# Reordered projection stream and prologue of the hybrid attention kernel, with the compression stages moved to other PSUM banks

A Trainium2 kernel in Tile, reviewed for correctness before it was run.

## The reference

~~~python
import math
import jax, jax.numpy as jnp
from jax import lax
import numpy as np
D_MODEL = 1024
BATCH = 1
SEQ = 512
DEPTH = 1
N_HEADS = 8
HEAD_DIM = 64
N_KV_HEADS = 2
GQA_REP = N_HEADS // N_KV_HEADS
D_ATTN = N_HEADS * HEAD_DIM
D_KV = N_KV_HEADS * HEAD_DIM
D_CONV = D_MODEL - D_ATTN
N_CONV_GROUPS = 8
CONV_K = 3
D_MIX = D_ATTN + D_CONV
CMP_BLOCK = 32
CMP_STRIDE = 16
CMP_HIDDEN = 2 * HEAD_DIM
SEL_BLOCK = 64
N_SEL = 16
WINDOW = 512
Q_BLOCK = 128
N_BUCKETS = 32
MAX_DISTANCE = 128
EPS = 1e-6
NEG = -1e30
FORCE_SCORE = 1e3
IN_SPLITS = (D_ATTN, 6 * D_KV, 3 * N_HEADS, D_ATTN, D_CONV, D_CONV, D_CONV, D_CONV)
IN_COLS = sum(IN_SPLITS)
kernel_name = "hymba_nsa_shortconv_hybrid"
def rms_norm(x, w):
    xf = x.astype(jnp.float32)
    y = xf * lax.rsqrt(jnp.mean(xf * xf, axis=-1, keepdims=True) + EPS)
    return (y * w.astype(jnp.float32)).astype(x.dtype)
def t5_bucket(dist):
    n = jnp.maximum(dist, 0)
    max_exact = N_BUCKETS // 2
    nf = jnp.maximum(n, 1).astype(jnp.float32)
    large = max_exact + (jnp.log(nf / max_exact) / math.log(MAX_DISTANCE / max_exact)
                         * (N_BUCKETS - max_exact)).astype(jnp.int32)
    large = jnp.minimum(large, N_BUCKETS - 1)
    return jnp.where(n < max_exact, n, large)
def masked_softmax(s, mask):
    s = jnp.where(mask, s, NEG)
    m = jnp.max(s, axis=-1, keepdims=True)
    p = jnp.where(mask, jnp.exp(s - m), 0.0)
    return p / jnp.maximum(jnp.sum(p, axis=-1, keepdims=True), 1e-30)
def compress(kv, w1, w2, pe):
    b, s, g, dk = kv.shape
    n_chunks = s // CMP_STRIDE
    per_block = CMP_BLOCK // CMP_STRIDE
    n_cmp = n_chunks - per_block + 1
    chunks = kv.reshape(b, n_chunks, CMP_STRIDE, g, dk)
    hid = 0.0
    for m in range(per_block):
        lo, hi = m * CMP_STRIDE, (m + 1) * CMP_STRIDE
        seg = chunks[:, m:m + n_cmp] + pe[lo:hi][None, None, :, None, :]
        hid = hid + jnp.einsum('bcjgd,jdh->bgch', seg, w1[lo:hi])
    return jnp.einsum('bgch,hd->bgcd', jax.nn.silu(hid), w2)
def cmp_to_sel_overlap(n_cmp, n_sel):
    start = np.arange(n_cmp) * CMP_STRIDE
    end = start + CMP_BLOCK
    sel_start = np.arange(n_sel) * SEL_BLOCK
    ov = (start[:, None] < sel_start[None, :] + SEL_BLOCK) & (end[:, None] > sel_start[None, :])
    return jnp.asarray(ov.astype(np.float32))
def nsa_mixer(q, k_cmp, v_cmp, k_slc, v_slc, k_win, v_win, gates,
              w_ck1, w_ck2, pe_k, w_cv1, w_cv2, pe_v, rel_bias):
    b, s = q.shape[:2]
    G, R, dk = N_KV_HEADS, GQA_REP, HEAD_DIM
    qh = (q * (HEAD_DIM ** -0.5)).reshape(b, s, G, R, dk)
    kc = compress(k_cmp, w_ck1, w_ck2, pe_k)
    vc = compress(v_cmp, w_cv1, w_cv2, pe_v)
    n_cmp = kc.shape[2]
    n_sel = s // SEL_BLOCK
    k_top = min(N_SEL, n_sel)
    cmp_end = jnp.arange(n_cmp, dtype=jnp.int32) * CMP_STRIDE + CMP_BLOCK - 1
    overlap = cmp_to_sel_overlap(n_cmp, n_sel)
    ks_blocks = k_slc.transpose(0, 2, 1, 3).reshape(b, G, n_sel, SEL_BLOCK, dk)
    vs_blocks = v_slc.transpose(0, 2, 1, 3).reshape(b, G, n_sel, SEL_BLOCK, dk)
    kw = jnp.pad(k_win.transpose(0, 2, 1, 3), ((0, 0), (0, 0), (WINDOW, 0), (0, 0)))
    vw = jnp.pad(v_win.transpose(0, 2, 1, 3), ((0, 0), (0, 0), (WINDOW, 0), (0, 0)))
    tbl_g = rel_bias.reshape(N_BUCKETS, G, R).transpose(1, 0, 2)
    bi = jnp.arange(b)[:, None, None, None]
    gi = jnp.arange(G)[None, :, None, None]
    sel_ids = jnp.arange(n_sel, dtype=jnp.int32)
    n_qb = s // Q_BLOCK
    q_blocks = qh.reshape(b, n_qb, Q_BLOCK, G, R, dk).transpose(1, 0, 3, 4, 2, 5)
    g_blocks = gates.reshape(b, n_qb, Q_BLOCK, 3, G, R).transpose(1, 3, 0, 4, 5, 2)
    def head_bias(bucket):
        bias = rel_bias[bucket].astype(jnp.float32)
        return bias.transpose(2, 0, 1).reshape(G, R, bucket.shape[0], bucket.shape[1])
    def block_fn(args):
        qb, gb, i = args
        q0 = i * Q_BLOCK
        t = q0 + jnp.arange(Q_BLOCK, dtype=jnp.int32)
        s_c = jnp.einsum('bgrqd,bgcd->bgrqc', qb, kc).astype(jnp.float32)
        dist_c = t[:, None] - cmp_end[None, :]
        p_c = masked_softmax(s_c + head_bias(t5_bucket(dist_c)), dist_c >= 0)
        o_c = jnp.einsum('bgrqc,bgcd->bgrqd', p_c.astype(vc.dtype), vc)
        imp = jnp.einsum('bgrqc,cn->bgqn', p_c, overlap)
        blk_t = t // SEL_BLOCK
        causal_blk = sel_ids[None, :] <= blk_t[:, None]
        forced = (sel_ids[None, :] == 0) | (sel_ids[None, :] == blk_t[:, None]) | (sel_ids[None, :] == blk_t[:, None] - 1)
        score = jnp.where(forced, FORCE_SCORE, jnp.where(causal_blk, imp, -1.0))
        _, idx = lax.top_k(score, k_top)
        k_g = ks_blocks[bi, gi, idx]
        v_g = vs_blocks[bi, gi, idx].reshape(b, G, Q_BLOCK, k_top * SEL_BLOCK, dk)
        s_s = jnp.einsum('bgrqd,bgqnkd->bgrqnk', qb, k_g).astype(jnp.float32)
        pos_s = idx[..., None] * SEL_BLOCK + jnp.arange(SEL_BLOCK, dtype=jnp.int32)
        dist_s = t[None, None, :, None, None] - pos_s
        bias_s = tbl_g[gi[..., None], t5_bucket(dist_s)].astype(jnp.float32)
        bias_s = bias_s.transpose(0, 1, 5, 2, 3, 4)
        flat = (b, G, R, Q_BLOCK, k_top * SEL_BLOCK)
        mask_s = (dist_s >= 0)[:, :, None].reshape(b, G, 1, Q_BLOCK, k_top * SEL_BLOCK)
        p_s = masked_softmax((s_s + bias_s).reshape(flat), mask_s)
        o_s = jnp.einsum('bgrqm,bgqmd->bgrqd', p_s.astype(v_g.dtype), v_g)
        kw_blk = lax.dynamic_slice_in_dim(kw, q0, WINDOW + Q_BLOCK, axis=2)
        vw_blk = lax.dynamic_slice_in_dim(vw, q0, WINDOW + Q_BLOCK, axis=2)
        pos_w = q0 - WINDOW + jnp.arange(WINDOW + Q_BLOCK, dtype=jnp.int32)
        dist_w = t[:, None] - pos_w[None, :]
        mask_w = (dist_w >= 0) & (dist_w < WINDOW) & (pos_w[None, :] >= 0)
        s_w = jnp.einsum('bgrqd,bgkd->bgrqk', qb, kw_blk).astype(jnp.float32)
        p_w = masked_softmax(s_w + head_bias(t5_bucket(dist_w)), mask_w)
        o_w = jnp.einsum('bgrqk,bgkd->bgrqd', p_w.astype(vw_blk.dtype), vw_blk)
        return gb[0][..., None] * o_c + gb[1][..., None] * o_s + gb[2][..., None] * o_w
    out = lax.map(block_fn, (q_blocks, g_blocks, jnp.arange(n_qb, dtype=jnp.int32)))
    return out.transpose(1, 0, 4, 2, 3, 5).reshape(b, s, D_ATTN)
def short_conv_mixer(h, b_gate, c_gate, conv_w):
    u = c_gate * h
    y = lax.conv_general_dilated(u, conv_w[:, None, :].astype(u.dtype), window_strides=(1,),
                                 padding=[(CONV_K - 1, 0)],
                                 dimension_numbers=('NWC', 'WIO', 'NWC'),
                                 feature_group_count=D_CONV)
    return b_gate * y
def setup_inputs(seed: int = 0) -> dict:
    key = jax.random.key(seed)
    ks = jax.random.split(key, 16)
    f32 = jnp.float32
    nrm = lambda k, shape, scale: jax.random.normal(k, shape, f32) * scale
    return {
        "x": nrm(ks[0], (BATCH, SEQ, D_MODEL), 1.0),
        "norm_w": 1.0 + nrm(ks[1], (DEPTH, D_MODEL), 0.01),
        "w_in": nrm(ks[2], (DEPTH, D_MODEL, IN_COLS), D_MODEL ** -0.5),
        "w_ck1": nrm(ks[3], (DEPTH, CMP_BLOCK, HEAD_DIM, CMP_HIDDEN), (CMP_BLOCK * HEAD_DIM) ** -0.5),
        "w_ck2": nrm(ks[4], (DEPTH, CMP_HIDDEN, HEAD_DIM), CMP_HIDDEN ** -0.5),
        "pe_k": nrm(ks[5], (DEPTH, CMP_BLOCK, HEAD_DIM), 0.02),
        "w_cv1": nrm(ks[6], (DEPTH, CMP_BLOCK, HEAD_DIM, CMP_HIDDEN), (CMP_BLOCK * HEAD_DIM) ** -0.5),
        "w_cv2": nrm(ks[7], (DEPTH, CMP_HIDDEN, HEAD_DIM), CMP_HIDDEN ** -0.5),
        "pe_v": nrm(ks[8], (DEPTH, CMP_BLOCK, HEAD_DIM), 0.02),
        "conv_w": nrm(ks[9], (DEPTH, CONV_K, D_CONV), CONV_K ** -0.5),
        "w_out": nrm(ks[10], (DEPTH, D_MIX, D_MODEL), D_MIX ** -0.5),
        "rel_bias": nrm(ks[11], (N_BUCKETS, N_HEADS), 0.5),
        "final_norm_w": 1.0 + nrm(ks[12], (D_MODEL,), 0.01),
    }
def reference(x, norm_w, w_in, w_ck1, w_ck2, pe_k, w_cv1, w_cv2, pe_v, conv_w, w_out,
              rel_bias, final_norm_w):
    b, s, _ = x.shape
    split_at = [int(c) for c in np.cumsum(IN_SPLITS)[:-1]]
    for l in range(DEPTH):
        h = rms_norm(x, norm_w[l])
        proj = h @ w_in[l]
        q, kv, gate_logits, z_attn, conv_h, conv_b, conv_c, z_conv = jnp.split(proj, split_at, axis=-1)
        k_cmp, v_cmp, k_slc, v_slc, k_win, v_win = [
            a.reshape(b, s, N_KV_HEADS, HEAD_DIM) for a in jnp.split(kv, 6, axis=-1)]
        gates = jax.nn.sigmoid(gate_logits).reshape(b, s, 3, N_HEADS)
        attn = nsa_mixer(q.reshape(b, s, N_HEADS, HEAD_DIM), k_cmp, v_cmp, k_slc, v_slc,
                         k_win, v_win, gates, w_ck1[l], w_ck2[l], pe_k[l],
                         w_cv1[l], w_cv2[l], pe_v[l], rel_bias)
        conv = short_conv_mixer(conv_h, conv_b, conv_c, conv_w[l])
        mixed = jnp.concatenate([attn * jax.nn.silu(z_attn), conv * jax.nn.silu(z_conv)], axis=-1)
        x = x + mixed @ w_out[l]
    return rms_norm(x, final_norm_w)
_drawn_inputs = setup_inputs
def setup_inputs(seed=0):
    import zlib
    import numpy as np
    out = dict(_drawn_inputs(seed))
    spreads = {}
    factors = {'norm_w': 6.722,
     'w_ck1': 21.088,
     'w_ck2': 19.969,
     'pe_k': 64.0,
     'pe_v': 64.0,
     'final_norm_w': 33.346,
     'w_cv1': 6.286,
     'w_cv2': 4.923,
     'rel_bias': 8.0}
    for name, (base, spread) in spreads.items():
        noise = np.random.default_rng([zlib.crc32(name.encode()), seed]).standard_normal(out[name].shape)
        drawn = base * np.exp(spread * noise) if base else spread * noise
        out[name] = __import__('jax').numpy.asarray(drawn.astype(out[name].dtype))
    for name, factor in factors.items():
        out[name] = (out[name] * factor).astype(out[name].dtype)
    return out
~~~

## The kernel before

This version read memory that it had not written, or went out of bounds:

~~~text
RuntimeError: Attempt to read data for sbuf tensor G_138 (id: 31) accessed memory that's uninitialized
~~~

~~~python
import math
from contextlib import ExitStack
import numpy as np
import concourse.bass as bass
import concourse.tile as tile
from concourse import mybir
from concourse._compat import with_exitstack
F32 = mybir.dt.float32
F32R = mybir.dt.float32r
BF16 = mybir.dt.bfloat16
F16 = mybir.dt.float16
AF = mybir.ActivationFunctionType
ALU = mybir.AluOpType
PSUM = bass.MemoryType.PSUM
DRAM = bass.MemoryType.DRAM
S = 512
D = 1024
NH = 8
DH = 64
NC = 31
NB = 32
EPS = 1e-6
NEG = -1e30
SCALE = DH ** -0.5
TOP = 2.0 ** 15
KC, VC, KS, KW = "kc", "vc", "ks", "kw"
START = (VC, KC, KS, KW)
COLS = {KC: (512,), VC: (640,), KS: (768,), KW: (1024,)}
for _j in range(4):
    COLS[f"q{_j}"] = (64 * _j, 256 + 64 * _j)
    COLS[f"za{_j}"] = (1304 + 64 * _j, 1560 + 64 * _j)
    for _n, _c in (("h", 1816), ("b", 2328), ("c", 2840), ("zc", 3352)):
        COLS[f"{_n}{_j}"] = (_c + 128 * _j,)
STREAM = ([f"q{j}" for j in range(4)] + [f"za{j}" for j in range(4)] + [f"zc{j}" for j in range(4)]
          + [f"{n}{j}" for n in "hcb" for j in range(4)])
CH = {c: i for i, c in enumerate(STREAM)}
C_VS, C_VW, C_G = 896, 1152, 1280
OUT_ORDER = (6, 7, 0, 1, 2, 4, 5, 3)
BANKS = {'proj': 2, 'S': 4, 'o': 2}
NP = 6
NW_RING = 4
LATER = (2400, 2400)
WARM = 8
LAG = 1
LAST = 384
Z_POOL = 2
CLO_DVE = (2, 3)
AHEAD = 2
HI_POOL = (3,)
FILL = {3: 7600, 2: 6600, 1: 5800, 0: 6200}
NW = 8
NCST = 237
NCP = 16
VG = 280
VK = ((0, 3), (3, 6), (6, 8))
def _bucket(dist):
    n = np.maximum(dist, 0)
    me = NB // 2
    nf = np.maximum(n, 1).astype(np.float32)
    lg = np.log(nf / np.float32(me)).astype(np.float32)
    large = me + (lg / np.float32(math.log(128 / me)) * np.float32(NB - me)).astype(np.int32)
    return np.where(n < me, n, np.minimum(large, NB - 1))
def _runs():
    col = NB - 1 - _bucket(S - 1 - np.arange(S))
    cut = [0] + [i for i in range(1, S) if col[i] != col[i - 1]] + [S]
    return [(int(col[a]), a, b) for a, b in zip(cut, cut[1:]) if col[a] < NB // 2]
RUNS = _runs()
TC = dict(schedule_with_timeline_sim=True)
SCRATCH = 1024
@with_exitstack
def hybrid_kernel(ctx: ExitStack, tc: tile.TileContext, xt0, xt, x, ws, wt, wv, w1k, w1v, cst, rbr, wo, fnw, out):
    nc = tc.nc
    ctx.enter_context(tc.manual_schedule(engines={mybir.EngineType.PE}))
    one = ctx.enter_context(tc.tile_pool(name="one", bufs=1))
    two = ctx.enter_context(tc.tile_pool(name="two", bufs=2))
    raw = ctx.enter_context(tc.tile_pool(name="raw", bufs=NW_RING))
    whl = ctx.enter_context(tc.tile_pool(name="whl", bufs=NW_RING))
    sm = ctx.enter_context(tc.tile_pool(name="sm", bufs=4))
    pp = ctx.enter_context(tc.tile_pool(name="pp", bufs=2, space=PSUM))
    dr = ctx.enter_context(tc.tile_pool(name="dr", bufs=1, space=DRAM))
    def bank(tag, name):
        return pp.tile([128, 512], F32, tag=tag, name=name, bufs=BANKS[tag])
    def f32(ap):
        return ap.bitcast(F32)
    xts = [one.tile([128, 2 * S + (0 if i else NW)], F32, tag=f"xq{i}", name=f"xt{i}") for i in range(4)]
    nws = xts[0][:, 0:NW]
    wsr = []
    def xk(k):
        o = (k % 2) * S + (0 if k > 1 else NW)
        return xts[k // 2][:, o:o + S]
    rbt = one.tile([NH, NB], F32, tag="tmpa", name="rbt")
    csts = one.tile([128, NCST], F32, name="csts")
    small = one.tile([128, 32], F32, name="small")
    kept = small[:, 0:13]
    pes = csts[:, 0:32].rearrange("p (a j) -> p a j", a=2)
    w2kk, w2vs = csts[:, 32:160], csts[:, 160:224]
    rms, cws = kept[:, 0:1], kept[:, 1:13].rearrange("p (j i) -> p j i", i=3)
    vrd = dr.tile([NCP, NH, 640], F32, name="vrd")
    vr = one.tile([NH, 640], F32, tag="convu", name="vr")
    w1p = [two.tile([128, 16, 128], F32, tag="PT", name=f"w1r{i}") for i in (1, 0)]
    w1p.reverse()
    nc.scalar.dma_start(out=rbt, in_=rbr)
    with tc.manual_schedule(engines={mybir.EngineType.SP}):
        for k in range(8):
            nc.sync.dma_start(out=xts[0][:, 0:NW + S] if k == 0 else xk(k), in_=xt0 if k == 0 else xt[k - 1])
            if k % 2 == 0:
                wsr.append(raw.tile([128, 2, 512], F32, tag="wraw", name=f"wsr{k}"))
            nc.sync.dma_start(out=wsr[-1][:, k % 2], in_=ws[:, k, :])
        nc.sync.dma_start(out=csts, in_=cst)
    sel = one.tile([128, 64], F32, name="sel")
    nc.gpsimd.memset(sel, 0.0)
    for base in (0, -64):
        nc.gpsimd.affine_select(out=sel, in_=sel, compare_op=ALU.not_equal, fill=1.0, base=base,
                                pattern=[[-1, 64]], channel_multiplier=1)
    halfeps = one.tile([128, 2], F32, name="halfeps")
    nhalf, epsb = halfeps[:, 0:1], halfeps[:, 1:2]
    nc.gpsimd.memset(nhalf, -0.5)
    nc.vector.memset(epsb, EPS)
    nc.scalar.activation(sm.tile([128, 1], F32, tag="ss", name="first"), epsb, AF.Abs_reciprocal_sqrt)
    ones = one.tile([128, 128], F32R, name="ones")
    nc.vector.memset(f32(ones), 1.0)
    nc.gpsimd.memset(vr[:, S:640], NEG)
    hhi = two.tile([128, 8, S], F32R, tag="big", name="hhi")
    hlo = two.tile([128, 8, S], F32R, tag="big", name="hlo")
    def sumsq(src, name):
        ss = sm.tile([128, 1], F32, tag="ss", name=f"ss_{name}")
        junk = two.tile([128] + list(src.shape[1:]), BF16, tag="mixf", name=f"sq_{name}")
        nc.scalar.activation(junk, src, AF.Square, scale=1.0 / 32.0, accum_out=ss)
        return ss
    def inv_rms(sa, sb, name):
        ms = sm.tile([128, 1], F32, tag="ms", name=f"ms_{name}", bufs=2)
        nc.vector.tensor_scalar(out=ms, in0=sa, scalar1=sb, scalar2=EPS, op0=ALU.add, op1=ALU.add)
        nc.gpsimd.tensor_tensor(out=ms, in0=ms, in1=nhalf, op=ALU.pow)
        return ms
    KCS = one.tile([128, 2, 32], F32R, name="KCS")
    nc.gpsimd.memset(f32(KCS), 0.0)
    K = one.tile([128, 2, 2, S], F32R, name="K")
    vcs = one.tile([128, 2, DH], F16, name="vcs")
    nc.gpsimd.memset(vcs, 0.0)
    zc = [one.tile([128, 2, S], F32, tag=f"zc{i}", name=f"zc{i}") for i in range(2)]
    G = one.tile([128, 4, 24], F32, name="G")
    V = one.tile([128, 4, 4, 128], F16, name="V")
    vsc = small[:, 13:23]
    vup, vdn = vsc[:, 8:9], vsc[:, 9:10]
    Q = []
    class Task:
        def __init__(self, load, split, mms, ready=lambda: True):
            self.load, self.split, self.mms, self.ready, self.t, self.w = load, split, mms, ready, None, None
    class Stream:
        def __init__(self):
            self.tasks, self.at, self.gen, self.loaded, self.halved = [], 0, None, 0, 0
            self.later = []
        def fetch(self, n):
            while self.loaded < min(n, len(self.tasks)):
                t = self.tasks[self.loaded]
                t.t = t.load() if t.load else None
                self.loaded += 1
        def ahead(self, n=AHEAD):
            while self.halved < min(self.at + n, len(self.tasks)):
                self.fetch(self.halved + 2)
                t = self.tasks[self.halved]
                if not t.ready():
                    return
                t.w = t.split(t.t) if t.split else None
                self.halved += 1
        def step(self):
            while self.at < len(self.tasks):
                if self.gen is None:
                    self.ahead()
                    t = self.tasks[self.at]
                    if self.halved <= self.at:
                        return None
                    self.gen = t.mms(t.w)
                cost = next(self.gen, None)
                if cost is not None:
                    if self.later:
                        self.later[0][0] -= cost
                        if self.later[0][0] <= 0:
                            self.later.pop(0)[1]()
                    return cost
                self.gen = None
                self.at += 1
            return None
        def fill(self, ns):
            while ns > 0:
                cost = self.step()
                if cost is None:
                    return
                ns -= cost
        def run(self, n):
            while self.at < n and self.step() is not None:
                pass
    st = Stream()
    def chunk_task(c, evac):
        def load():
            t = raw.tile([128, 8, 128], F32, tag="wraw", name=f"wraw{c}")
            nc.sync.dma_start(out=t, in_=wt[CH[c]])
            return t
        def split(t):
            hi = whl.tile([128, 8, 128], F32R, tag="whi", name=f"whi{c}")
            lo = whl.tile([128, 8, 128], F32R, tag="wlo", name=f"wlo{c}")
            nc.scalar.copy(hi, t)
            for ks in (slice(0, 4), slice(4, 8)):
                nc.gpsimd.tensor_sub(lo[:, ks], t[:, ks], f32(hi[:, ks]))
            return hi, lo
        def mms(w):
            hi, lo = w
            ps = bank("proj", f"ps{c}")
            for k in range(8):
                nc.tensor.matmul(ps, hi[:, k, :], hhi[:, k, :], start=(k == 0), stop=False)
                yield 216
                nc.tensor.matmul(ps, hi[:, k, :], hlo[:, k, :], start=False, stop=False)
                yield 216
                nc.tensor.matmul(ps, lo[:, k, :], hhi[:, k, :], start=False, stop=(k == 7))
                if k == 7:
                    evac(ps)
                yield 216
        st.tasks.append(Task(load, split, mms))
    def normed(ps):
        nc.vector.tensor_mul(ps, ps, R)
        return ps
    def silu_to(dst, conv=False):
        def evac(ps):
            nc.scalar.activation(dst(), normed(ps), AF.Silu)
            if conv:
                nc.gpsimd.tensor_mul(dst(), dst(), R)
        return evac
    def keys_to(br, ps):
        normed(ps)
        nc.scalar.copy(K[:, 0, br], ps)
        nc.vector.tensor_sub(K[:, 1, br], ps, f32(K[:, 0, br]))
    pv, vf = [], []
    def largest(mx):
        tp = bank("o", "vmt")
        nc.tensor.matmul(tp[0:1, 0:64], mx, sel, start=True, stop=True)
        m1 = sm.tile([1, 1], F32, tag="su", name="vm1")
        nc.vector.tensor_reduce(out=m1, in_=tp[0:1, 0:64], axis=mybir.AxisListType.X, op=ALU.max)
        nc.vector.tensor_scalar(out=m1, in0=m1, scalar1=1e-18, scalar2=1.0 / TOP, op0=ALU.max, op1=ALU.mult)
        st.later.append([LATER[1], lambda: scaled(m1)])
    def scaled(m1):
        tp = bank("o", "vdn")
        ones1 = one.tile([1, 128], F32, tag="tmpa", name="ones1")
        nc.vector.memset(ones1, 1.0)
        nc.tensor.matmul(tp[:, 0:1], ones1, m1, start=True, stop=True)
        nc.vector.tensor_copy(vdn, tp[:, 0:1])
        nc.vector.reciprocal(vup, vdn)
        nc.vector.tensor_scalar(out=vdn, in0=vdn, scalar1=1.0 / TOP, scalar2=None, op0=ALU.mult)
        src = vf[0].rearrange("p t (b d) -> p t b d", d=DH)
        nc.scalar.mul(V[:, :, :, 0:DH], src, vup)
        nc.vector.scalar_tensor_tensor(out=V[:, :, :, DH:2 * DH], in0=src, scalar=vup, in1=V[:, :, :, 0:DH],
                                       op0=ALU.mult, op1=ALU.subtract)
        for r in (0, 32):
            nc.scalar.mul(vcs[r:r + NC], vcf[0:NC], vup[0:NC])
        nc.vector.scalar_tensor_tensor(out=vcs[64:64 + NC], in0=vcf[0:NC], scalar=vup[0:NC], in1=vcs[0:NC],
                                       op0=ALU.mult, op1=ALU.subtract)
        nc.scalar.activation(G, G, AF.Exp)
        nc.vector.tensor_scalar(out=G, in0=G, scalar1=1.0, scalar2=1.0 / TOP, op0=ALU.add, op1=ALU.mult)
    def value_task(k0, k1):
        def load():
            t = raw.tile([128, k1 - k0, VG], F32, tag="wraw", name=f"wv{k0}")
            nc.sync.dma_start(out=t, in_=wv[:, k0:k1, :])
            return t
        def split(t):
            hi = whl.tile([128, k1 - k0, VG], F32R, tag="whi", name=f"wvhi{k0}")
            lo = whl.tile([128, k1 - k0, VG], F32R, tag="wlo", name=f"wvlo{k0}")
            nc.scalar.copy(hi, t)
            nc.gpsimd.tensor_sub(lo, t, f32(hi))
            return hi, lo
        def mms(w):
            hi, lo = w
            if k0 == 0:
                pv.extend(bank("proj" if t < 2 else "o", f"pv{t}") for t in range(4))
                vf.append(two.tile([128, 4, 256], F32, tag="cvh", name="vf"))
            for tb in range(4):
                tsl = slice(tb * 128, (tb + 1) * 128)
                o = pv[tb][:, 0:VG]
                for k in range(k0, k1):
                    nc.tensor.matmul(o, hhi[:, k, tsl], hi[:, k - k0, :], start=(k == 0), stop=False)
                    yield 120
                    nc.tensor.matmul(o, hhi[:, k, tsl], lo[:, k - k0, :], start=False, stop=False)
                    yield 120
                    nc.tensor.matmul(o, hlo[:, k, tsl], hi[:, k - k0, :], start=False, stop=(k == 7))
                    yield 120
                if k1 == 8:
                    nc.scalar.mul(vf[0][:, tb], pv[tb][:, 0:256], rs[tb])
                    nc.vector.tensor_scalar(out=G[:, tb, :], in0=pv[tb][:, 256:280], scalar1=nrs[tb], scalar2=80.0,
                                            op0=ALU.mult, op1=ALU.min)
                    nc.vector.tensor_reduce(out=vsc[:, tb:tb + 1], in_=vf[0][:, tb], axis=mybir.AxisListType.X,
                                            op=ALU.max, apply_absolute_value=True)
            if k1 == 8:
                mx = sm.tile([128, 1], F32, tag="ms", name="vmx", bufs=2)
                nc.vector.tensor_reduce(out=mx, in_=vsc[:, 0:4], axis=mybir.AxisListType.X, op=ALU.max)
                nc.vector.tensor_tensor(out=mx[0:NC], in0=mx[0:NC], in1=vcm[0:NC], op=ALU.max)
                st.later.append([LATER[0], lambda: largest(mx)])
        st.tasks.append(Task(load, split, mms))
    def queries_to(j):
        def evac(ps):
            q2 = one.tile([128, 2, S], F32R, tag=f"xq{j}", name=f"Q{j}")
            nc.vector.scalar_tensor_tensor(out=ps, in0=ps, scalar=SCALE, in1=R, op0=ALU.mult, op1=ALU.mult)
            nc.scalar.copy(q2[:, 0], ps)
            nc.vector.tensor_sub(q2[:, 1], ps, f32(q2[:, 0]))
            Q.append(q2)
        return evac
    hy, mc = {}, []
    def conv_h(j):
        def evac(ps):
            hy[j] = two.tile([128, 2, S], F32, tag="cvh", name=f"ch{j}")
            nc.scalar.copy(hy[j][:, 0, :], ps)
            nc.gpsimd.tensor_mul(hy[j][:, 0, :], hy[j][:, 0, :], R2)
        return evac
    def conv_c(j):
        def evac(ps):
            hs, y = hy[j][:, 0, :], hy[j][:, 1, :]
            u = one.tile([128, S + 2], F32, tag="convu", name=f"cu{j}")
            nc.gpsimd.memset(u[:, 0:2], 0.0)
            nc.vector.tensor_mul(u[:, 2:S + 2], ps, hs)
            nc.vector.tensor_scalar(out=y, in0=u[:, 0:S], scalar1=cws[:, j, 0:1], scalar2=None, op0=ALU.mult)
            for i in (1, 2):
                nc.vector.scalar_tensor_tensor(out=y, in0=u[:, i:i + S], scalar=cws[:, j, i:i + 1], in1=y,
                                               op0=ALU.mult, op1=ALU.add)
            nc.gpsimd.tensor_mul(y, y, zc[j // 2][:, j % 2, :])
        return evac
    def conv_b(j):
        def evac(ps):
            if not mc:
                t = one.tile([128, 2, 4, S], F32R, tag="mixc", name="mc")
                mc.extend(t[:, i] for i in range(2))
            y = hy[j][:, 1, :]
            nc.vector.tensor_mul(y, ps, y)
            nc.scalar.copy(mc[0][:, j, :], y)
            (nc.vector if j in CLO_DVE else nc.gpsimd).tensor_sub(mc[1][:, j, :], y, f32(mc[0][:, j, :]))
        return evac
    ys, woa, fnwb = [], [], []
    wcs, open_ = {}, {}
    def wo_load(half, kp, n):
        t = raw.tile([128, 2, 512], F32, tag="wraw", name=f"wo{half}{kp}{n}")
        nc.sync.dma_start(out=t, in_=wo[half, kp, n])
        return t
    def conv_out_task(kp, n):
        def split(t):
            if not ys:
                for i, y in enumerate((one.tile([128, 4, 256], F32, tag="zc0", name="y0"), T[:, 0:4, 0:256],
                                       two.tile([128, 4, 256], F32, tag="cvh", name="y2"), T[:, 4:8, 0:256])):
                    nc.sync.dma_start(out=y, in_=x[i * 128:(i + 1) * 128, :].rearrange("p (a c) -> p a c", c=256))
                    ys.append(y)
            hi = whl.tile([128, 2, 512], F32R, tag="whi", name=f"wochi{kp}{n}")
            lo = whl.tile([128, 2, 512], F32R, tag="wlo", name=f"woclo{kp}{n}")
            nc.scalar.copy(hi, t)
            nc.gpsimd.tensor_sub(lo, t, f32(hi))
            return hi, lo
        def block(tb, kps):
            tsl = slice(tb * 128, (tb + 1) * 128)
            if kps[0] == 0:
                open_[tb] = bank("proj", f"pc{n}{tb}")
            ps = open_[tb]
            for kq in kps:
                hi, lo = wcs[kq]
                for k in range(2):
                    last = (kq, k) == (1, 1)
                    nc.tensor.matmul(ps, mc[0][:, 2 * kq + k, tsl], hi[:, k, :], start=(kq + k == 0), stop=False)
                    yield 216
                    nc.tensor.matmul(ps, mc[0][:, 2 * kq + k, tsl], lo[:, k, :], start=False, stop=False)
                    yield 216
                    nc.tensor.matmul(ps, mc[1][:, 2 * kq + k, tsl], hi[:, k, :], start=False, stop=last)
                    if last:
                        yv = ys[tb][:, 2 * n:2 * n + 2]
                        nc.vector.tensor_add(yv, quarters(ps), yv)
                    yield 216
        def mms(w):
            wcs[kp] = w
            for tb in range(2):
                yield from block(tb, (kp,))
            if kp:
                for tb in range(2, 4):
                    yield from block(tb, (0, 1))
        st.tasks.append(Task(lambda: wo_load(1, kp, n), split, mms))
    def woa_task(i):
        def split(t):
            if not woa:
                woa.extend(two.tile([128, 4, D], F32R, tag="big", name=f"woa{i}") for i in range(2))
            hi, lo = (w[:, 2 * (i // 2):2 * (i // 2) + 2, (i % 2) * 512:(i % 2 + 1) * 512] for w in woa)
            nc.scalar.copy(hi, t)
            nc.gpsimd.tensor_sub(lo, t, f32(hi))
        def mms(w):
            return iter(())
        st.tasks.append(Task(lambda: wo_load(0, i // 2, i % 2), split, mms))
    def quarters(ap):
        return ap.rearrange("p (a c) -> p a c", c=256)
    merged = []
    def finish_task(qb):
        def split(t):
            if not fnwb:
                t = one.tile([128, D], F32, tag="mixc", name="fnwb")
                nc.sync.dma_start(out=t, in_=fnw.to_broadcast([128, D]))
                fnwb.append(quarters(t))
            zs = za[:, :, qb * 128:(qb + 1) * 128]
            mh = whl.tile([128, 4, 128], F32R, tag="whi", name=f"mahi{qb}")
            ml = whl.tile([128, 4, 128], F32R, tag="wlo", name=f"malo{qb}")
            for gs in (slice(0, 2), slice(2, 4)):
                nc.scalar.copy(mh[:, gs], zs[:, gs])
                nc.vector.tensor_sub(ml[:, gs], zs[:, gs], f32(mh[:, gs]))
            return mh, ml
        def mms(w):
            mh, ml = w
            ss = []
            y = ys[qb]
            z = raw.tile([128, D], F32, tag="wraw", name=f"z{qb}")
            cuts = (0, 512, 1024) if qb else (0, 512, 768, 1024)
            parts = [slice(a, b) for a, b in zip(cuts, cuts[1:])]
            for n, ns in enumerate(parts):
                ps = bank("proj", f"po{qb}{n}")[:, 0:ns.stop - ns.start]
                cost = 216 * (ns.stop - ns.start) // 512
                for k in range(4):
                    nc.tensor.matmul(ps, mh[:, k, :], woa[0][:, k, ns], start=(k == 0), stop=False)
                    yield cost
                    nc.tensor.matmul(ps, mh[:, k, :], woa[1][:, k, ns], start=False, stop=False)
                    yield cost
                    nc.tensor.matmul(ps, ml[:, k, :], woa[0][:, k, ns], start=False, stop=(k == 3))
                    yield cost
                yv = y[:, ns.start // 256:ns.stop // 256]
                nc.vector.tensor_add(yv, quarters(ps), yv)
                ss.append(sumsq(yv, f"out{qb}{n}"))
                (nc.gpsimd if qb >= Z_POOL else nc.vector).tensor_mul(
                    quarters(z[:, ns]), yv, fnwb[0][:, ns.start // 256:ns.stop // 256])
            if len(ss) > 2:
                nc.vector.tensor_add(ss[0], ss[0], ss[1])
            rs = inv_rms(ss[0], ss[-1], f"out{qb}")
            for eng, ns in ((nc.vector, slice(0, LAST)), (nc.scalar, slice(0 if qb else LAST, D))):
                if eng is nc.scalar:
                    nc.scalar.mul(z[:, ns], z[:, ns], rs)
                elif qb == 0:
                    nc.vector.tensor_scalar(out=z[:, ns], in0=z[:, ns], scalar1=rs, scalar2=None, op0=ALU.mult)
                else:
                    continue
                nc.sync.dma_start(out=out[qb * 128:(qb + 1) * 128, ns], in_=z[:, ns])
        st.tasks.append(Task(None, split, mms, lambda: merged.count(qb) == 2))
    for j in range(2):
        chunk_task(f"q{j}", queries_to(j))
    for k0, k1 in VK:
        value_task(k0, k1)
    for j in range(2, 4):
        chunk_task(f"q{j}", queries_to(j))
    for j in range(4):
        chunk_task(f"za{j}", silu_to(lambda j=j: za[:, j, :]))
    for j in range(4):
        chunk_task(f"zc{j}", silu_to(lambda j=j: zc[j // 2][:, j % 2, :], True))
    for j2 in (0, 2):
        for j in (j2, j2 + 1):
            chunk_task(f"h{j}", conv_h(j))
            chunk_task(f"c{j}", conv_c(j))
        for j in (j2, j2 + 1):
            chunk_task(f"b{j}", conv_b(j))
    for t in OUT_ORDER:
        if t < 4:
            conv_out_task(t % 2, t // 2)
        else:
            woa_task(t - 4)
    for qb in (3, 2, 1, 0):
        finish_task(qb)
    sqa = one.tile([128, 4, S], F32, tag="za", name="sqa")
    sqs = [sqa[:, k] for k in range(4)] + [two.tile([128, S], F32, tag="P", name=f"sq{i}", bufs=NP) for i in range(4)]
    ADDS = ((), ((0, 1, 'P'),), (), ((2, 3, 'V'), (0, 2, 'V')), (), ((4, 5, 'P'), (0, 4, 'V')), ((0, 6, 'V'),),
            ((0, 7, 'V'),))
    pk = {c: bank("S", f"pk_{c}") for c in START}
    whs = []
    def load_w1(kv):
        for i in range(2):
            nc.sync.dma_start(out=w1p[kv][:, 8 * i:8 * i + 8], in_=(w1k, w1v)[kv][:, 8 * i:8 * i + 8])
    with tc.manual_schedule(engines={mybir.EngineType.DVE}):
        for b, i0, i1 in RUNS:
            nc.vector.tensor_copy(vr[:, i0:i1], rbt[:, b:b + 1].to_broadcast([NH, i1 - i0]))
        nc.vector.tensor_copy(vr[:, 512 - NB // 2:512], rbt[:, NB // 2:NB])
    with tc.manual_schedule(engines={mybir.EngineType.SP}):
        st.fetch(1)
        nc.sync.dma_start(out=vrd.rearrange("b h i -> h b i"), in_=vr.unsqueeze(1).to_broadcast([NH, NCP, 640]))
        load_w1(1)
        st.fetch(2)
        T = one.tile([128, NH, 512], F32, name="T")
        for p0 in range(0, 128, NCP):
            nc.sync.dma_start(out=T[p0:p0 + NCP], in_=bass.AP(tensor=vrd.tensor, offset=vrd.offset + 127 - p0,
                                                             ap=[[NH * 640 - 1, NCP], [640, NH], [1, 512]]))
        st.fetch(3)
        load_w1(0)
    R = one.tile([128, S], F32, name="R")
    R2 = one.tile([128, S], F32, name="R2")
    rst = small[:, 23:31].rearrange("p (a t) -> p a t", a=2)
    rs, nrs = ([rst[:, i, t:t + 1] for t in range(4)] for i in range(2))
    kas = {}
    def blocks(kv):
        ps = normed(pk[VC if kv else KC])
        kas[kv] = []
        for half in range(2):
            ka = two.tile([128, 8, 2, NC], F32, tag="P", name=f"kaf{kv}{half}", bufs=NP)
            kp = one.tile([128, 8, 2, 64], F32R, tag=f"zc{half}", name=f"kap{kv}{half}")
            nc.gpsimd.memset(f32(kp[:, :, :, 62:64]), 0.0)
            for jj in range(2):
                for g in range(2):
                    src = ps[g * 64:(g + 1) * 64, :].rearrange("p (c r j) -> p j r c", r=8, j=2)
                    pe = pes[jj * 64:(jj + 1) * 64, kv, half * 8:(half + 1) * 8]
                    nc.vector.tensor_add(ka[jj * 64:(jj + 1) * 64, :, g, :], src[:, jj, :, half:half + NC],
                                         pe.unsqueeze(2).to_broadcast([64, 8, NC]))
            kaf = ka.rearrange("p j g c -> p j (g c)")
            nc.scalar.copy(kp[:, :, 0, 0:62], kaf)
            nc.gpsimd.tensor_sub(kp[:, :, 1, 0:62], kaf, f32(kp[:, :, 0, 0:62]))
            kas[kv].append(kp)
    w1s = {}
    def split_w1(kv):
        w1s[kv] = one.tile([128, 2, 16, 128], F32R, tag="mixc", name=f"w1_{kv}")
        for i in range(4):
            hi, lo = (w1s[kv][:, p, 4 * i:4 * i + 4] for p in range(2))
            nc.scalar.copy(hi, w1p[kv][:, 4 * i:4 * i + 4])
            nc.vector.tensor_sub(lo, w1p[kv][:, 4 * i:4 * i + 4], f32(hi))
    with tc.manual_schedule(engines={mybir.EngineType.Activation, mybir.EngineType.DVE, mybir.EngineType.Pool}):
        warm = bank("o", "warm")
        for i in range(WARM):
            nc.tensor.matmul(warm[:, 0:128], f32(ones), f32(ones), start=True, stop=True)
        for k in range(8):
            if k % 2 == 0:
                whs.append([whl.tile([128, 2, 512], F32R, tag=n, name=f"{n}s{k}") for n in ("whi", "wlo")])
            nc.scalar.mul(hhi[:, k], xk(k), nws[:, k:k + 1])
            wh, wl = (t[:, k % 2] for t in whs[-1])
            nc.scalar.copy(wh, wsr[k // 2][:, k % 2])
            nc.vector.scalar_tensor_tensor(out=hlo[:, k], in0=xk(k), scalar=nws[:, k:k + 1], in1=f32(hhi[:, k]),
                                           op0=ALU.mult, op1=ALU.subtract)
            nc.gpsimd.tensor_sub(wl, wsr[k // 2][:, k % 2], f32(wh))
            nc.scalar.activation(sqs[k], xk(k), AF.Square)
            for i, j, e in ADDS[k]:
                (nc.vector if e == "V" else nc.gpsimd).tensor_add(sqs[i], sqs[i], sqs[j])
        def start_mm(k, part):
            for i, c in enumerate(START):
                wh, wl = (t[:, k % 2, i * 128:(i + 1) * 128] for t in whs[k // 2])
                if part == 0:
                    nc.tensor.matmul(pk[c], wh, hhi[:, k], start=(k == 0), stop=False)
                elif part == 1:
                    nc.tensor.matmul(pk[c], wl, hhi[:, k], start=False, stop=False)
                else:
                    nc.tensor.matmul(pk[c], wh, hlo[:, k], start=False, stop=(k == 7))
        for k in range(8):
            start_mm(k, 0)
            if k >= LAG:
                start_mm(k - LAG, 1)
                start_mm(k - LAG, 2)
        st.ahead(1)
        mq = [two.tile([128, S], F32R, tag="P", name=f"mq{i}", bufs=NP) for i in range(2)]
        nc.scalar.copy(mq[0], sqs[0])
        nc.vector.tensor_sub(mq[1], sqs[0], f32(mq[0]))
        rb = bank("o", "rb")
        for i in range(2):
            nc.tensor.matmul(rb, ones, mq[i], start=(i == 0), stop=(i == 1))
        for k in range(8 - LAG, 8):
            start_mm(k, 1)
            start_mm(k, 2)
        r0, r1 = (two.tile([128, S], F32, tag="P", name=f"r{i}", bufs=NP) for i in range(2))
        nc.scalar.activation(r0, rb, AF.Abs_reciprocal_sqrt, bias=epsb, scale=1.0 / D)
        nc.scalar.activation(sm.tile([128, 1], F32, tag="ss", name="gate"), epsb, AF.Silu)
        nc.vector.scalar_tensor_tensor(out=r1, in0=r0, scalar=-0.5 / D, in1=r0, op0=ALU.mult, op1=ALU.mult)
        nc.vector.scalar_tensor_tensor(out=r1, in0=rb, scalar=EPS * D, in1=r1, op0=ALU.add, op1=ALU.mult)
        nc.vector.scalar_tensor_tensor(out=R, in0=r1, scalar=1.5, in1=r0, op0=ALU.add, op1=ALU.mult)
        st.ahead(2)
        nc.gpsimd.tensor_copy(kept, csts[:, 224:237])
        blocks(1)
        keys_to(1, pk[KW])
    keys_to(0, pk[KS])
    split_w1(1)
    za = one.tile([128, 4, S], F32, tag="za", name="za")
    def by_tokens():
        rsx = two.tile([128, 4, 32], F32, tag="mixf", name="rsx")
        for a in range(0, 128, 32):
            nc.vector.transpose(out=rsx[a:a + 32], in_=R[a:a + 32].rearrange("p (t c) -> p t c", t=4)[:, :, a:a + 32])
        nc.vector.tensor_copy(rst[:, 0], rsx[:, :, 0])
        nc.vector.tensor_scalar(out=rst[:, 1], in0=rsx[:, :, 0], scalar1=-1.0, scalar2=None, op0=ALU.mult)
        nc.gpsimd.tensor_mul(R2, R, R)
    hds, hss = {}, {}
    def hidden(kv):
        hp = bank("o", f"hid{kv}")
        for jp in range(16):
            nc.tensor.matmul(hp[:, 0:256].rearrange("p (a h) -> p a h", a=2), kas[kv][jp // 8][:, jp % 8],
                             w1s[kv][:, :, jp, :], start=(jp == 0), stop=(jp == 15))
        hd = two.tile([128, 256], F32, tag="mixf", name=f"hd{kv}")
        nc.vector.tensor_copy(hd, hp[:, 0:256])
        hds[kv] = hd
    def hidden_sum(kv):
        hp = bank("o", f"hsum{kv}")
        for i in range(2):
            nc.tensor.matmul(hp[:, 0:2 * NC], hds[kv][:, i * 128:(i + 1) * 128], sel[:, 0:2 * NC], start=(i == 0),
                             stop=(i == 1))
        hs = one.tile([128, 2, NC], F32, name=f"hs{kv}")
        nc.scalar.activation(hs, hp[:, 0:2 * NC].rearrange("p (g c) -> p g c", g=2), AF.Silu)
        hss[kv] = hs
    def compressed_keys():
        kp = bank("o", "kcp")
        nc.tensor.matmul(kp[:, 0:2 * NC], w2kk, hss[0].rearrange("p g c -> p (g c)"), start=True, stop=True)
        for g in range(2):
            gs, src = slice(64 * g, 64 * g + 64), kp[64 * g:64 * g + 64, g * NC:(g + 1) * NC]
            nc.scalar.copy(KCS[gs, 0, 0:NC], src)
            nc.vector.tensor_sub(KCS[gs, 1, 0:NC], src, f32(KCS[gs, 0, 0:NC]))
    vcf = one.tile([32, 2, 64], F32, name="vcf")
    vcm = one.tile([32, 1], F32, name="vcm")
    def compressed_values():
        vp = bank("o", "vcp")
        for g in range(2):
            nc.tensor.matmul(vp[0:NC, g * 64:(g + 1) * 64], hss[1][:, g, :], w2vs, start=True, stop=True)
        nc.vector.tensor_copy(vcf[0:NC], vp[0:NC, 0:128].rearrange("p (g d) -> p g d", g=2))
        nc.vector.tensor_reduce(out=vcm[0:NC], in_=vcf[0:NC], axis=mybir.AxisListType.XY, op=ALU.max,
                                apply_absolute_value=True)
    def neg_bias_max(dst, src, bias, mx):
        nc.vector.tensor_tensor_reduce(out=dst, in0=src, in1=bias, scale=-1.0, scalar=3e38, op0=ALU.add,
                                       op1=ALU.min, accum_out=mx)
    def inv_weight(su, ginv, name):
        d = sm.tile([128] + list(su.shape[1:]), F32, tag="den", name=name)
        nc.vector.scalar_tensor_tensor(out=d, in0=su, scalar=1e-30, in1=ginv, op0=ALU.max, op1=ALU.mult)
        nc.vector.reciprocal(d, d)
        return d
    ROWS = [slice(0, 64), slice(64, 128)]
    PARTS = ((0, 0), (1, 0), (0, 1))
    class Compressed:
        def __init__(self, qb):
            self.qb, self.nv, self.t0 = qb, 8 * (qb + 1) - 1, (3 - qb) * 128 + 31
        def scores(self):
            qb, nv = self.qb, self.nv
            qs = slice(qb * 128, (qb + 1) * 128)
            pc = one.tile([128, NH, 32], F32, tag="pc", name=f"pc{qb}")
            p16 = one.tile([128, NH, 4, 32], F16, tag="pc16", name=f"pc16_{qb}")
            nc.gpsimd.memset(p16, 0.0)
            sc = [bank("S", f"sc{qb}{g}")[:, 0:128].rearrange("p (j c) -> p j c", j=4) for g in range(2)]
            for j in range(4):
                for n, (a, b) in enumerate(PARTS):
                    for g in range(2):
                        nc.tensor.matmul(sc[g][:, j], Q[j][ROWS[g], a, qs], KCS[ROWS[g], b], start=(n == 0),
                                         stop=(n == 2))
            pcv = pc[:, :, 0:nv]
            for g in range(2):
                nc.vector.tensor_add(pcv[:, 4 * g:4 * g + 4], sc[g][:, :, 0:nv],
                                     T[:, 4 * g:4 * g + 4, self.t0:self.t0 + 16 * (nv - 1) + 1:16])
            mx = sm.tile([128, NH], F32, tag="mx", name=f"mxc{qb}")
            nc.vector.tensor_reduce(out=mx, in_=pcv, axis=mybir.AxisListType.X, op=ALU.max)
            nc.vector.tensor_sub(pcv, pcv, mx.unsqueeze(2).to_broadcast([128, NH, nv]))
            nc.scalar.activation(pcv, pcv, AF.Exp)
            su = sm.tile([128, NH], F32, tag="su", name=f"suc{qb}")
            nc.vector.tensor_reduce(out=su, in_=pcv, axis=mybir.AxisListType.X, op=ALU.add)
            d = inv_weight(su, G[:, qb, 0:NH], f"denc{qb}")
            if qb == 0:
                nc.vector.tensor_scalar(out=d, in0=d, scalar1=rms, scalar2=None, op0=ALU.mult)
            nc.gpsimd.tensor_mul(pcv, pcv, d.unsqueeze(2).to_broadcast([128, NH, nv]))
            for i in (0, 2):
                nc.scalar.copy(p16[:, :, i, 0:nv], pcv)
            nc.gpsimd.tensor_sub(p16[:, :, 1, 0:nv], pcv, p16[:, :, 0, 0:nv])
            self.pt = one.tile([128, NH, 128], F16, tag="ptc", name=f"ptc{qb}")
            nc.sync.dma_start_transpose(out=self.pt, in_=p16.rearrange("p h a c -> p (h a c)"))
    class Group:
        def __init__(self, qb, jj, cmp):
            self.qb, self.jj, self.cmp = qb, jj, cmp
            self.L, self.off = 128 * (qb + 1), (3 - qb) * 128
            self.qs = slice(qb * 128, (qb + 1) * 128)
            self.ob, self.n_pv = None, 0
        def product(self, v, p):
            if self.ob is None:
                self.ob = bank("o", f"o{self.qb}{self.jj}")
            self.n_pv += 1
            for g in range(2):
                nc.tensor.matmul(self.ob[ROWS[g], 0:256], v(g), p(g), start=(self.n_pv == 1),
                                 stop=(self.n_pv == 6 * (self.qb + 1) + 1))
        def merge(self):
            h0 = 2 * self.jj
            self.product(lambda g: vcs[:, g], lambda g: self.cmp.pt[:, 4 * g + h0:4 * g + h0 + 2])
            zs = za[:, h0:h0 + 2, self.qs]
            nc.vector.scalar_tensor_tensor(out=zs, in0=self.ob[:, 0:256].rearrange("p (j t) -> p j t", j=2), scalar=vdn,
                                           in1=zs, op0=ALU.mult, op1=ALU.mult)
            merged.append(self.qb)
    class Unit:
        def __init__(self, gr, brs):
            self.gr, self.brs, self.nm = gr, brs, f"{gr.qb}{gr.jj}{brs[0]}"
        def scores(self):
            gr, nm, brs = self.gr, self.nm, self.brs
            L, nb = gr.L, len(brs)
            self.ngm = sm.tile([128, nb, 2, 2], F32, tag="mx", name=f"mx{nm}")
            self.su = sm.tile([128, nb, 2, 2], F32, tag="su", name=f"su{nm}")
            self.P = []
            for j2 in range(2):
                q = Q[2 * gr.jj + j2]
                s = [bank("S", f"s{nm}{j2}{g}")[:, 0:nb * L].rearrange("p (b c) -> p b c", b=nb) for g in range(2)]
                for n, (a, b) in enumerate(PARTS):
                    for g in range(2):
                        nc.tensor.matmul(s[g], q[ROWS[g], a, gr.qs], K[ROWS[g], b, brs[0]:brs[0] + nb, 0:L],
                                         start=(n == 0), stop=(n == 2))
                for g in range(2):
                    P = two.tile([128, nb, L], F32, tag="P", name=f"P{nm}{j2}{g}", bufs=NP)
                    self.P.append(P)
                    for i in range(nb):
                        ngm = self.ngm[:, i, j2, g:g + 1]
                        neg_bias_max(P[:, i], s[g][:, i], T[:, 4 * g + 2 * gr.jj + j2, gr.off:512], ngm)
                        nc.scalar.activation(P[:, i], P[:, i], AF.Exp, bias=ngm, scale=-1.0,
                                             accum_out=self.su[:, i, j2, g:g + 1])
            self.weigh()
        def weigh(self):
            gr, nm, brs = self.gr, self.nm, self.brs
            qb, nb, jj = gr.qb, len(brs), gr.jj
            ginv = G[:, qb].rearrange("p (b g j) -> p b j g", b=3, g=2)[:, 1 + brs[0]:1 + brs[0] + nb, 2 * jj:2 * jj + 2]
            ds = []
            for i in range(nb):
                ds.append(inv_weight(self.su[:, i], ginv[:, i], f"den{nm}{i}"))
            pt = self.pt = two.tile([128, 2, 2, nb * 2 * (qb + 1), 128], F16, tag="PT", name=f"pt{nm}")
            for j2 in range(2):
                p16 = two.tile([128, 2, nb, 2, gr.L], F16, tag="P16", name=f"p16{nm}{j2}", bufs=3)
                for g in range(2):
                    for i in range(nb):
                        P, c = self.P[2 * j2 + g][:, i], ds[i][:, j2, g:g + 1]
                        if 2 * j2 + g in HI_POOL:
                            nc.gpsimd.tensor_scalar(out=p16[:, g, i, 0], in0=P, scalar1=c, scalar2=None, op0=ALU.mult)
                        else:
                            nc.scalar.mul(p16[:, g, i, 0], P, c)
                        nc.vector.scalar_tensor_tensor(out=p16[:, g, i, 1], in0=P, scalar=c, in1=p16[:, g, i, 0],
                                                       op0=ALU.mult, op1=ALU.subtract)
                nc.sync.dma_start_transpose(out=pt[:, j2].rearrange("p g n t -> p (g n) t"),
                                            in_=p16.rearrange("p g b a l -> p (g b a l)"))
        def values(self):
            gr = self.gr
            n = gr.qb + 1
            for i, br in enumerate(self.brs):
                for kb in range(n):
                    for a, b in PARTS:
                        gr.product(lambda g: V[:, kb, 2 * br + g, a * DH:(a + 1) * DH],
                                   lambda g: self.pt[:, :, g, (2 * i + b) * n + kb])
    units, cmps = [], {qb: Compressed(qb) for qb in range(4)}
    for qb in (3, 2, 1, 0):
        for jj in range(2):
            gr = Group(qb, jj, cmps[qb])
            units.extend(Unit(gr, brs) for brs in (((1,), (0,)) if qb else ((0, 1),)))
    by_tokens()
    blocks(0)
    st.run(2)
    hidden(1)
    units[0].scores()
    st.fill(1500)
    hidden_sum(1)
    st.fill(1500)
    compressed_values()
    split_w1(0)
    st.fill(4500)
    units[1].scores()
    st.run(5)
    st.fill(1000)
    hidden(0)
    st.fill(1500)
    hidden_sum(0)
    st.fill(1500)
    compressed_keys()
    st.run(7)
    cmps[3].scores()
    for n in range(2, len(units) + 2):
        u = units[n - 2]
        u.values()
        if u.brs[-1] == 0 or len(u.brs) == 2:
            u.gr.merge()
        if n < len(units):
            units[n].scores()
            qb = units[n].gr.qb
            st.fill(FILL[qb] // 2)
            if n + 1 < len(units) and units[n + 1].gr.qb != qb:
                cmps[qb - 1].scores()
            st.fill(FILL[qb] // 2)
        else:
            st.fill(FILL[0])
    st.run(len(st.tasks))
def _layout(inp):
    def c(a):
        return np.ascontiguousarray(a)
    w = np.asarray(inp["w_in"])[0]
    wk = w.reshape(8, 128, w.shape[1]).transpose(1, 0, 2)
    def cols(n):
        return np.concatenate([wk[:, :, a:a + 128 // len(COLS[n])] for a in COLS[n]], 2)
    vg = np.concatenate([wk[:, :, C_VS:C_VS + 128], wk[:, :, C_VW:C_VW + 128], wk[:, :, C_G:C_G + 24]], 2)
    wo = np.asarray(inp["w_out"])[0]
    wo = np.concatenate([wo[0:512].reshape(2, 4, 64, D).transpose(1, 0, 2, 3).reshape(512, D), wo[512:]])
    wo = wo.reshape(2, 2, 2, 128, 2, 512).transpose(0, 1, 4, 3, 2, 5)
    def w1(a):
        return c(np.asarray(a)[0].reshape(16, 128, 128).transpose(1, 0, 2))
    def pe(a):
        return np.asarray(a)[0].reshape(16, 128).T
    w2k, w2v = np.asarray(inp["w_ck2"])[0], np.asarray(inp["w_cv2"])[0]
    cw = np.asarray(inp["conv_w"])[0].reshape(3, 4, 128).transpose(2, 1, 0).reshape(128, 12)
    rmask = (np.arange(128) >= 31).astype(np.float32)[:, None]
    xt = np.asarray(inp["x"])[0].T.reshape(8, 128, S)
    nw = np.asarray(inp["norm_w"])[0].reshape(8, 128).T
    cst = np.concatenate([pe(inp["pe_k"]), pe(inp["pe_v"]), w2k, w2k, w2v, rmask, cw], 1)
    return {
        "xt0": c(np.concatenate([nw, xt[0]], 1)),
        "xt": c(xt[1:]),
        "x": c(np.asarray(inp["x"])[0]),
        "ws": c(np.concatenate([cols(n) for n in START], 2)),
        "wt": c(np.stack([cols(n) for n in STREAM])),
        "wv": c(vg),
        "w1k": w1(inp["w_ck1"]), "w1v": w1(inp["w_cv1"]),
        "cst": c(cst),
        "rbr": c(np.asarray(inp["rel_bias"])[::-1].T),
        "wo": c(wo),
        "fnw": c(np.asarray(inp["final_norm_w"])[None]),
    }
def kernel(**inputs):
    import concourse.bacc as _bacc
    from concourse.bass_utils import run_bass_kernel_spmd as _run
    nc = _bacc.Bacc("TRN2", target_bir_lowering=False, num_devices=1, dynamic_dma_scratch_size=SCRATCH)
    arrays, args = {}, []
    for name, a in _layout(inputs).items():
        arrays[f"in_{name}"] = a
        args.append(nc.dram_tensor(f"in_{name}", a.shape, mybir.dt.from_np(a.dtype), kind="ExternalInput").ap())
    args.append(nc.dram_tensor("out_0", (S, D), F32, kind="ExternalOutput").ap())
    with tile.TileContext(nc, **TC) as tc:
        hybrid_kernel(tc, *args)
    r = _run(nc, [arrays], core_ids=[0])
    return r.results[0]["out_0"].reshape(1, S, D)
~~~

## The change

The value and gate projection now runs first in the tensor-engine stream, ahead of all four query chunks, so that `G`, `V` and the value scale exist before the first attention unit weighs its probabilities. The value projection holds both "proj" banks and both "o" banks while it accumulates, so the compression stages (`hid`, `hsum`, `kcp`, `vcp`) take banks of tag "S". The prologue is re-timed with `st.run` and `st.fill`: compressed values are ready before the value scale is taken, and `units[0]` and `units[1]` are scored once their queries exist.

~~~diff
--- before.py
+++ after.py
@@ -433,13 +433,11 @@
                 else:
                     continue
                 nc.sync.dma_start(out=out[qb * 128:(qb + 1) * 128, ns], in_=z[:, ns])
         st.tasks.append(Task(None, split, mms, lambda: merged.count(qb) == 2))
-    for j in range(2):
-        chunk_task(f"q{j}", queries_to(j))
     for k0, k1 in VK:
         value_task(k0, k1)
-    for j in range(2, 4):
+    for j in range(4):
         chunk_task(f"q{j}", queries_to(j))
     for j in range(4):
         chunk_task(f"za{j}", silu_to(lambda j=j: za[:, j, :]))
     for j in range(4):
@@ -571,34 +569,34 @@
         nc.vector.tensor_scalar(out=rst[:, 1], in0=rsx[:, :, 0], scalar1=-1.0, scalar2=None, op0=ALU.mult)
         nc.gpsimd.tensor_mul(R2, R, R)
     hds, hss = {}, {}
     def hidden(kv):
-        hp = bank("o", f"hid{kv}")
+        hp = bank("S", f"hid{kv}")
         for jp in range(16):
             nc.tensor.matmul(hp[:, 0:256].rearrange("p (a h) -> p a h", a=2), kas[kv][jp // 8][:, jp % 8],
                              w1s[kv][:, :, jp, :], start=(jp == 0), stop=(jp == 15))
         hd = two.tile([128, 256], F32, tag="mixf", name=f"hd{kv}")
         nc.vector.tensor_copy(hd, hp[:, 0:256])
         hds[kv] = hd
     def hidden_sum(kv):
-        hp = bank("o", f"hsum{kv}")
+        hp = bank("S", f"hsum{kv}")
         for i in range(2):
             nc.tensor.matmul(hp[:, 0:2 * NC], hds[kv][:, i * 128:(i + 1) * 128], sel[:, 0:2 * NC], start=(i == 0),
                              stop=(i == 1))
         hs = one.tile([128, 2, NC], F32, name=f"hs{kv}")
         nc.scalar.activation(hs, hp[:, 0:2 * NC].rearrange("p (g c) -> p g c", g=2), AF.Silu)
         hss[kv] = hs
     def compressed_keys():
-        kp = bank("o", "kcp")
+        kp = bank("S", "kcp")
         nc.tensor.matmul(kp[:, 0:2 * NC], w2kk, hss[0].rearrange("p g c -> p (g c)"), start=True, stop=True)
         for g in range(2):
             gs, src = slice(64 * g, 64 * g + 64), kp[64 * g:64 * g + 64, g * NC:(g + 1) * NC]
             nc.scalar.copy(KCS[gs, 0, 0:NC], src)
             nc.vector.tensor_sub(KCS[gs, 1, 0:NC], src, f32(KCS[gs, 0, 0:NC]))
     vcf = one.tile([32, 2, 64], F32, name="vcf")
     vcm = one.tile([32, 1], F32, name="vcm")
     def compressed_values():
-        vp = bank("o", "vcp")
+        vp = bank("S", "vcp")
         for g in range(2):
             nc.tensor.matmul(vp[0:NC, g * 64:(g + 1) * 64], hss[1][:, g, :], w2vs, start=True, stop=True)
         nc.vector.tensor_copy(vcf[0:NC], vp[0:NC, 0:128].rearrange("p (g d) -> p g d", g=2))
         nc.vector.tensor_reduce(out=vcm[0:NC], in_=vcf[0:NC], axis=mybir.AxisListType.XY, op=ALU.max,
@@ -727,25 +725,25 @@
             gr = Group(qb, jj, cmps[qb])
             units.extend(Unit(gr, brs) for brs in (((1,), (0,)) if qb else ((0, 1),)))
     by_tokens()
     blocks(0)
-    st.run(2)
+    st.run(1)
     hidden(1)
-    units[0].scores()
     st.fill(1500)
     hidden_sum(1)
-    st.fill(1500)
+    split_w1(0)
+    st.fill(2500)
     compressed_values()
-    split_w1(0)
-    st.fill(4500)
-    units[1].scores()
-    st.run(5)
-    st.fill(1000)
+    st.run(4)
     hidden(0)
     st.fill(1500)
     hidden_sum(0)
+    st.run(5)
+    units[0].scores()
     st.fill(1500)
     compressed_keys()
+    st.run(6)
+    units[1].scores()
     st.run(7)
     cmps[3].scores()
     for n in range(2, len(units) + 2):
         u = units[n - 2]
~~~

## The check

The check is the build for the chip, then a run in the instruction-level simulator with its race detector on. The run must end, and the outputs must be finite and agree with the reference within bounds. The ways it can end:

A. it passes
B. a data race: two accesses to the same memory (SBUF, PSUM or DRAM) that nothing orders, a PSUM bank conflict among them
C. a semaphore race: a wait that different increments can meet, or an increment or clear that is not ordered with a wait and can change what the wait sees
D. deadlock or hang: instructions wait on each other for ever, whether the build finds the cycle, the simulator stops, or the run times out
E. NaN or inf turns up in an output or on the way
F. wrong values: finite, but they differ from the reference by more than the check allows
G. a read of memory that was never written or still holds another tile's data, or an access out of bounds
H. the build refuses the kernel: no space, an operand or instruction that the hardware rules do not allow, or a check of the builder such as low-precision accumulation
I. the chip stops the program with an error

## The review, before the run

**Order of `G` (the earlier failure).** Stream tasks are now v0–v2 (0–2), q0–q3 (3–6) and za0–za3 (7–10).
- The end of v2 queues `largest` after 2400 ns, and `largest` queues `scaled` after another 2400.
- A chunk step costs 216, so each wait takes 12 steps. `scaled` is therefore emitted at q0's 24th and last step, inside `st.run(4)`.
- `units[0].scores()` follows `st.run(5)`, so it reads a finished `G`. Closed.

**`vcm`, `vcf`.** `run(1)` plus the two fills (13 and 21 steps) leave v1 at 35 of 36 steps when `compressed_values()` is emitted. The reads at the end of v2 come later. Safe.

**PSUM.**
- `pv0`/`pv1` hold "proj" and `pv2`/`pv3` hold "o" until the evacuation in v2. `hid`, `hsum`, `vcp` and `kcp` no longer need "o".
- The "S" banks come free from `pk` through `blocks` and `keys_to`, none of whose reads of `pk` waits on later PE work.
- Each open value group owns its bank, so no foreign `start` clears its bits (the Trainium skill, PSUM page).
- `vmt` and `vdn` come after the `pv2`/`pv3` evacuation. Safe.

**SBUF slots.**
- `w1_0` (tag "mixc") waits only for `hidden(1)`, which is earlier on PE.
- `kap0*` reuses `kap1*`, also freed by `hidden(1)`.
- `pt` needs a "PT" slot, and both `w1r` tiles are split before `units[0]`.
- The four "wraw" and "whi"/"wlo" slots are freed by the start matmuls in ring order. No slot cycle found.

**Queries.** `units[0]` and `units[1]` use `Q[0]` and `Q[1]`, ready after `run(5)`. `cmps[3]` uses all four after `run(7)`, and `KCS` is filled before it. Safe.

**`za` against `merge` (least trusted).** `merge()` takes `zs = za[:, h0:h0 + 2, self.qs]` and passes `in1=zs`. For group (qb 3, jj 0) that reads `za[:, 0]` and `za[:, 1]` at tokens 384–511. Apart from the merges themselves, those planes are written only by the evacuations of za0 and za1, at stream steps 24 and 48 counted from za0.
- `st.run(7)` stops as soon as `at` is 7, having taken one step of za0.
- Loop n=2 emits `units[0].values()` and `units[2].scores()`, then two `st.fill(3800)`. Each is 18 steps of 216, so 36 in all, and the position is 37.
- Loop n=3 emits `units[1].values()`. Since `brs` is `(0,)`, `u.gr.merge()` follows at once, before that trip's fill.

37 is below 48. za0 has been evacuated, but za1 is 13 steps into its matmuls, so nothing has written `za[:, 1, 384:512]`.

Tile orders a read after writes already traced. It cannot order this one after a write emitted later; instead za1's SiLU is ordered behind the merge. The slot's previous tenant under tag "za" is `sqa`, whose `sqs[1]` filled the same bytes. The merge therefore reads bytes of `za` that were never written and still hold the earlier tile's squares, which the simulator refuses.

If that read were tolerated, za1's later SiLU would overwrite the merged attention and the output would be wrong.

Neither the loop nor `FILL` changed, so the old version had the same gap. It stopped sooner, on `G`. `ready` gates only `finish_task`; no guard ties `merge` to the za tasks.

The next merge, (3, 1) at n=5, has 1 + 72 + 32 = 105 steps against the 96 needed. Only the first merge is short.

**Other late reuse.** `y1`/`y3` overwrite `T` only from the conv_out splits, about 480 stream steps on. The last qb 2 scores come at about step 169. Safe.

**Numerics.** The scale and softmax arithmetic is unchanged.

Chances: A 4%, B 1%, C 1%, D 4%, E 1%, F 5%, G 82%, H 1%, I 1%.
Forecast: G

## The result

The version read memory that it had not written, or went out of bounds.

~~~text
RuntimeError: Attempt to read data for sbuf tensor za_415 (id: 66) accessed memory that's potentially conflicting with
  - sqa_140 (line 458, id: 33)
~~~

## The repair

A later version passed the same check. Against the failing version:

~~~diff
--- before.py
+++ after.py
@@ -745,6 +745,7 @@
     units[1].scores()
     st.run(7)
     cmps[3].scores()
+    st.run(8)
     for n in range(2, len(units) + 2):
         u = units[n - 2]
         u.values()
~~~

## Why

**The lines.** `Group.merge` builds `zs = za[:, h0:h0 + 2, self.qs]` and passes it as `in1=zs`. For qb 3, jj 0 this reads planes 0 and 1 of `za` at tokens 384 to 511. Apart from the merges themselves, each plane is written only by the SiLU evacuation of its own chunk, `chunk_task(f"za{j}", silu_to(lambda j=j: za[:, j, :]))`. Nothing ties the merge to those chunks; only the amount of stream work emitted before it decides.

**The count.** A chunk yields 24 steps of 216, and its evacuation is emitted in the 24th. The stream after the change is three value tasks, q0 to q3, then za0 to za3, so za0 is task 7.

- `st.run(7)` returns once `at` is 7. The step that moves `at` to 7 also takes the first step of za0, so the position is 1.
- The first trip, n=2, calls `st.fill(FILL[qb] // 2)` twice with 3800. Each call takes 18 steps, since 17 × 216 = 3672 is still short. The position is 37.
- The second trip, n=3, handles `units[1]`, whose `brs` is `(0,)`. It emits `values()` and then `merge()`, before that trip's fills.

Plane 1 needs position 48. At 37, za0 has been evacuated and za1 is 13 steps into its matmuls. Tile orders a read behind writes already emitted, so this read gets no producer for plane 1, and za1's later SiLU is ordered behind the merge.

**The message.** `sqa` was allocated earlier with the same tag, "za", in a pool with one buffer. `sqs[1]`, the squares of the second input chunk, lies in the bytes of plane 1. `za` took the slot at its first write, but plane 1 still held those squares. The tool therefore names `sqa_140` as the conflict and does not call the bytes uninitialised.

**What the change did.** It removed the earlier stop on `G`: `units[0].scores()` now follows `st.run(5)`, and `scaled` is emitted inside `st.run(4)`. It did not create the `za` gap. In the old order za0 was also task 7, and `st.run(7)`, the loop and `FILL` were the same, so the count is again 37. The old version stopped on `G` before reaching it.

**The repair.** It is one line, `st.run(8)`, before the loop. It finishes za0 and takes one step of za1, which is position 25. With the 36 steps of the first trip the position is 61, past 48, so za1's SiLU is emitted before the merge and Tile orders the read after it. The merge of (3, 1) at n=5 needs 96. It had 1 + 36 + 36 + 32 = 105 before and has 129 now.

This cures the fault, because the merge now reads real SiLU values and no later write overwrites its result. The protection is still a step count, with 13 steps to spare at the first merge. A smaller `FILL[3]` or a longer stream in front could open the gap again. Calling `st.run(9)` before that merge would finish za1 first whatever the fills are, as long as za1 stays task 8 (not run).

**Not settled.** The message names neither the reading instruction nor the plane; both come from the count. The only other reader of `za`, the split in `finish_task`, comes far later in the stream, and a repair that only advances the stream passed. No run shows the old version reaching this point, and none shows what the extra line costs in time.

## On a chip

It would do harm on a chip. By the code, the merge would multiply attention by leftover squares in plane 1, and za1's SiLU, ordered after it, would then overwrite the result, leaving plane 1 at tokens 384 to 511 without its attention factor: finite but wrong output. This rests on the code and on how Tile orders accesses; no chip run is shown.

## The review in hindsight

The review forecast G and named the tile and the earlier tenant that the message later showed, `za` and `sqa`. It also named the reader, the first `merge()`, which the message does not show.

The deciding step was to treat `st.fill` and `st.run` as counters and set the merge against them: "37 is below 48." That needed three readings of the code. `run` stops when `at` reaches its argument, with one step of the next task taken. A fill of 3800 is 18 steps. The merge sits ahead of its own trip's fills.

It also did not stop at the `G` fault that the change visibly addresses, and it noted that the loop and `FILL` were unchanged, so the gap was older than the change. The count for (3, 1), 105 against 96, agrees with a repair that had to help only the first merge. One detail beside the main argument was wrong: the "wraw" slots are freed by the copies and subtractions that split the weights, not by the start matmuls, which read the "whi" and "wlo" tiles. The forecast did not rest on it.

## What to carry to other kernels

When a hand-built stream interleaves producers and consumers by a time budget, turn each budget into steps and compare the position at every consumer with the step that emits its producer. Tile orders a read only behind writes already emitted, so a read emitted too early gets no wait for that producer and finds whatever the slot held before. When a change fixes one such early read, count the remaining consumers too: the first stop hides the later ones.
